# A change to a kernel

A Trainium2 kernel in raw Bass. Each change is traced through the code before it is run; then its result is given, and at the end why.

## The inputs

From the reference program:

~~~python
D_MODEL = 1024
BATCH = 1
SEQ = 256
DEPTH = 4
CHUNK = 64
N_MIXERS = 3
HEAD_DIM = 64
N_HEADS = D_MODEL // HEAD_DIM
D_FF = -(-8 * D_MODEL // (3 * 256)) * 256
RMS_EPS = 1e-6
ROPE_THETA = 10000.0
RW_DECAY_LORA = max(32, int(round(1.8 * D_MODEL ** 0.5 / 32)) * 32)
RW_AAA_LORA = max(32, int(round(1.8 * D_MODEL ** 0.5 / 32)) * 32)
RW_MV_LORA = max(32, int(round(1.3 * D_MODEL ** 0.5 / 32)) * 32)
RW_GATE_LORA = max(32, int(round(0.6 * D_MODEL ** 0.8 / 32)) * 32)
RW_GN_EPS = HEAD_DIM * 1e-5
SB_QBLOCK = 128
DS_TOPK_MAX = 256
DS_IDX_HEADS = 8
DS_IDX_DIM = 64
DS_QBLOCK = CHUNK
DS_IN_WIDTH = 3 * D_MODEL + DS_IDX_HEADS * DS_IDX_DIM + DS_IDX_DIM + DS_IDX_HEADS
N_RWKV = (DEPTH + 2) // 3
N_SB = (DEPTH + 1) // 3
N_DSA = DEPTH // 3
DEPTH_2 = 2
GRID_W = 64
CTX_LEN = 256
EPS = 1e-6
N_MOD = 9
D_FF_2 = 2816
CONV_A_W = 256
CONV_A_K = 3
SGU_W = 256
SGU_GROUPS = 4
SGU_GROUP_W = SGU_W // SGU_GROUPS
CHUNK_2 = 128
DA_HEADS = 4
DA_HEAD_DIM = 64
CONF_W = 256
def setup_inputs(seed=0):
    out = dict(first_inputs(seed))
    for name, value in second_inputs(seed + 1).items():
        if name != "x":
            out[name + "_2"] = value
    return out
def setup_inputs(seed=0):
    import zlib
    import numpy as np
    out = dict(_drawn_inputs(seed))
    spreads = {}
    factors = {'norm_mix': 3.098,
     'norm_ffn': 3.861,
     'rw_w1': 8.0,
     'rw_w2': 8.0,
     'rw_a0': 3.478,
     'rw_v0': 8.0,
     'rw_v1': 3.573,
     'rw_v2': 3.525,
     'rw_k_k': 5.325,
     'rw_k_a': 3.224,
     'rw_ln_w': 7.197,
     'rw_ln_b': 7.513,
     'ds_q_norm': 8.0,
     'ds_k_norm': 8.0,
     'norm_g_2': 4.588,
     'sgu_b_2': 56.1,
     'lam_p_2': 3.077,
     'subln_g_2': 200.0,
     'conf_db_2': 64.0,
     'conf_ln_g_2': 200.0,
     'conf_ln_b_2': 200.0,
     'final_g_2': 23.686}
    for name, (base, spread) in spreads.items():
        noise = np.random.default_rng([zlib.crc32(name.encode()), seed]).standard_normal(out[name].shape)
        drawn = base * np.exp(spread * noise) if base else spread * noise
        out[name] = jnp.asarray(drawn.astype(out[name].dtype))
    for name, factor in factors.items():
        out[name] = (out[name] * factor).astype(out[name].dtype)
    return out
~~~

## The kernel

This version passes the check below. Parts that the changes do not touch are left out, as marked.

~~~python
from contextlib import ExitStack, contextmanager
import numpy as np
import concourse.bass as bass
import concourse.mybir as mybir
F32 = mybir.dt.float32
F32R = mybir.dt.float32r
ACT = mybir.ActivationFunctionType
ALU = mybir.AluOpType
AX_X = mybir.AxisListType.X
P = 128
S = 256
TT = S // P
D = 1024
C = D // P
# ... lines 15 to 20 left out
NCH = S // CHUNK
L_W, L_A, L_G, L_V = 64, 64, 160, 32
# ... lines 23 to 30 left out
RING = 4
# ... lines 32 to 57 left out
    def after(self, eng, sem, n=1):
        have = self.at(eng, sem) + n
        self.start(eng, sem, have)
        if (sem, name_of(eng)) in self.turns:
            i, per = self.turns[sem, name_of(eng)]
            assert have > 0
            return i * per + have
        return have if have > 0 else None
# ... lines 66 to 76 left out
class Projection:
    def __init__(self, name, steps, panels, tokens_out=False, direct=False, by_chunk=False):
# ... lines 79 to 84 left out
        self.tiles = TT if tokens_out else 1 + max(p[4] for p in panels)
        self.body = RING // self.tiles
        self.n_panels = steps * self.pps
        self.n_tiles = 0 if direct else steps * self.tiles
# ... lines 89 to 93 left out
    return Projection(name, C, [(w, 0, 0, 1, 0, operand)], by_chunk=True)
def pair(name, w_a, col_a, kc_a, w_b, col_b, kc_b, n_out, operand_a, operand_b):
    return Projection(name, n_out // P, [(w_a, col_a, 0, kc_a, 0, operand_a), (w_b, col_b, 0, kc_b, 1, operand_b)])
def constants():
# ... lines 98 to 100 left out
    parts = {}
    parts["ident"] = p == f
    parts["headones"] = p // DH == f // DH
# ... lines 104 to 110 left out
    parts["rot_head"] = rot
# ... lines 112 to 118 left out
    parts["rot_axial"] = rot
    inv = (1.0 / (np.float32(10000.0) ** (np.arange(half, dtype=np.float32) / np.float32(half)))).astype(np.float32)
    ang = (np.arange(S, dtype=np.float32)[None, :] * inv[np.arange(P) % half][:, None]).astype(np.float32)
    parts["cos_head"], parts["sin_head"] = np.cos(ang), np.sin(ang)
# ... lines 123 to 126 left out
    parts["cos_axial"], parts["sin_axial"] = np.cos(ang), np.sin(ang)
    parts["earlier"] = np.concatenate([(st * P + p) < t[:, st * P:] for st in range(TT)], axis=1)
    parts["after"] = p > f
    j, i = np.arange(P)[:, None] % CHUNK, np.arange(CHUNK)[None, :]
    parts["before"] = j < i
    parts["upto"] = j <= i
    parts["below"] = j > i
    for lv in range(6):
        b = 2 ** lv
        parts[f"upper{lv}"] = ((j // b) % 2 == 0) & (i // b == j // b + 1)
        parts[f"lower{lv}"] = ((i // b) % 2 == 0) & (j // b == i // b + 1)
    parts["eye64"] = j == i
    parts["carry"] = np.broadcast_to(t % CHUNK != 0, (P, S))
    at, cols, n = {}, [], 0
    for name, a in parts.items():
# ... lines 142 to 146 left out
def vector_rows():
    rows, at, n = [], {}, 0
    for name, k in (("norm_mix", DEPTH), ("norm_ffn", DEPTH), ("rw_mix", 12), ("rw_w0", 2), ("rw_a0", 2),
# ... lines 150 to 163 left out
def build(nc, a, out, CONST_AT):
# ... lines 165 to 168 left out
    ADA_GROUPS = N_MOD * D // ADA_N
    ADA_FIRST = ADA_GROUPS - 4 * NCH
    ADA_SETS = 3
    with ExitStack() as ctx:
# ... lines 173 to 190 left out
        CTX = sb("CTX", C * S)
# ... lines 192 to 207 left out
        W = []
# ... lines 209 to 229 left out
        def vec(name, row, c):
            return VEC_v[:, c, VAT[name] + row:VAT[name] + row + 1]
# ... lines 232 to 234 left out
        after, repeat = counts.after, counts.repeat
# ... lines 236 to 254 left out
        mixed_ready = sem("mixed_ready")
# ... lines 256 to 261 left out
        bank_free = sem("bank_free")
# ... lines 263 to 277 left out
        dve_step = sem("dve_step")
# ... lines 279 to 284 left out
        lora_in = sem("lora_in")
# ... lines 286 to 330 left out
        h_ready = sem("h_ready")
# ... lines 332 to 381 left out
        for layer in range(DEPTH):
            if layer % 3 == 0:
                for j, n in enumerate("rkv"):
                    plan((by_chunk if n == "r" else entire)(f"rw{layer}.{n}", a["rw_w_rkv"][layer // 3, j], A))
                plan(Projection(f"ada{layer // 3}", ADA_GROUPS * RING // ADA_SETS,
                                [(a["w_ada_2"][layer // 3], 0, 0, C, 0, None)], direct=True))
                plan(dense(f"rw{layer}.out", a["rw_w_out"][layer // 3], 0, D, OUT))
# ... lines 389 to 464 left out
        def ada_slot(rnd, j):
            k = rnd % ADA_SETS
            return (raw[j], raw_landed[j]) if k == 0 else (ada_raw[(k - 1) * RING + j], ada_landed[(k - 1) * RING + j])
        def ada_panel_of(rnd, j):
            if rnd < ADA_FIRST:
                return j % ADA_FIRST, rnd * (RING // ADA_FIRST) + j // ADA_FIRST
            quad, quarter = divmod(rnd - ADA_FIRST, RING)
            return ADA_FIRST + RING * quad + j, quarter
        def sp_direct(sp, name):
# ... lines 474 to 477 left out
            for rnd in range(ADA_GROUPS):
                if rnd == 1:
                    sp.wait_ge(panels_done, before)
                for j in range(RING):
                    if rnd == 0:
                        sp.wait_ge(lo_ready, after(sp, lo_ready))
                    elif rnd >= ADA_SETS:
                        sp.wait_ge(direct_used, used + RING * (rnd - ADA_SETS) + j + 1)
                    group, quarter = ada_panel_of(rnd, j)
                    dst, landed = ada_slot(rnd, j)
# ... lines 488 to 559 left out
        def act_prepare(act, host, s):
            if (host, s) in SUMS_AT:
                if host == "ffn3.down":
                    act.wait_ge(x_ready, after(act, x_ready, 4))
                elif host == "mix1c.k":
                    act.wait_ge(bank_free, tiles_of("f11x.down"))
                elif host == "mix0c.d":
                    act.wait_ge(bank_free, tiles_of("f10x.down"))
                elif host == "mix0x.d":
                    act.wait_ge(bank_free, tiles_of("mix0c.o"))
# ... lines 570 to 658 left out
        def dve_residual(dve, name, x, gate=None, between=None):
# ... lines 660 to 674 left out
            dve.wait_ge(bank_free, tiles_of(name))
# ... lines 676 to 680 left out
        def pe_panels(pe, name, fills=1, by_hand=False, chunked=False, chunk_ready=operand_ready, after_first=None):
# ... lines 682 to 689 left out
            def tokens_step(s, j):
                for k, (_, _, k0, nk, _, (oh, ol)) in enumerate(g.panels):
                    slot = (g.p0 + j * g.pps + k) % RING
                    pe.wait_ge(lo_ready, after(pe, lo_ready))
                    for tt in range(TT):
                        if k == 0:
                            free_bank()
                        ps = bank[(g.t0 + j * g.tiles + tt) % RING][:, 0:g.width]
# ... lines 698 to 704 left out
            def step(s, j):
# ... lines 706 to 708 left out
                for k, (_, _, k0, nk, tile, (oh, ol)) in enumerate(g.panels):
                    slot = (g.p0 + j * g.pps + k) % RING
                    ps = bank[(g.t0 + j * g.tiles + tile) % RING]
# ... lines 712 to 746 left out
        def dve_tiles(dve, name, take, per=None, by_hand=False):
            g = G[name]
            def step(s, j):
                dve.wait_ge(panels_done, after(dve, panels_done, g.pps))
                take(s, j, [bank[(g.t0 + j * g.tiles + t) % RING] for t in range(g.tiles)])
# ... lines 752 to 754 left out
            dve.wait_ge(bank_free, tiles_of(name))
# ... lines 756 to 831 left out
        def tiles_of(name):
            return G[name].t0 + G[name].n_tiles
# ... lines 834 to 846 left out
        def act_ffn(act, name):
            f = FFN[name]
            if f.explicit:
                g = G[f"{name}.up"]
                done = sum(x.steps for x in order[:order.index(g)] if x.name.endswith(".up"))
                def silu_of(s, j, k):
                    if k == 0:
                        act.wait_ge(hidden_ready, after(act, hidden_ready))
                        act.activation(silu[j % 2][:, :], bank[(g.t0 + j * g.tiles) % RING][:, 0:S],
# ... lines 856 to 899 left out
        def dve_ffn(dve, name):
# ... lines 901 to 912 left out
            def step(s, j):
                banks = [bank[(g.t0 + j * g.tiles + t) % RING] for t in range(g.tiles)]
# ... lines 915 to 938 left out
            dve.wait_ge(bank_free, tiles_of(f"{name}.up"))
# ... lines 940 to 959 left out
        RW_H, RW_D, RW_XA, RW_XB, RW_R, RW_K, RW_A, RW_CUM, RW_G = W[0], W[1], W[2], CTX, W[3], W[4], W[6], W[7], W[8]
# ... lines 961 to 984 left out
        def lora_parts(layer):
            parts = [("w", RW_XB, lw1, L_W), ("a", RW_XB, la1, L_A)]
            if layer:
                parts.append(("v", RW_XA, lv1, L_V))
            return parts + [("g", RW_XB, lg1, L_G)]
# ... lines 990 to 995 left out
            sp.dma_start(lg2[:, :], a["rw_g2"][j][0:P, :]).then_inc(lora_landed, 16)
            sp.dma_start(lgv2[0:32, :], a["rw_g2"][j][P:L_G, :]).then_inc(lora_landed, 16)
            if j:
                sp.dma_start(lv1[:, :].rearrange("p (c m) -> p c m", m=L_V),
                                            a["rw_v1"][j - 1].rearrange("(c p) m -> p c m", p=P)).then_inc(lora_landed, 16)
                sp.dma_start(lgv2[32:64, :], a["rw_v2"][j - 1]).then_inc(lora_landed, 16)
        def pe_lora(pe, part, first=False):
            pe_lora_in(pe, part, first)
            pe_lora_out(pe, part)
        def pe_lora_in(pe, part, first=False):
            name, x, w1, n = part
            pe.wait_ge(lora_in, after(pe, lora_in))
            if not first:
                pe.wait_ge(lora_taken, after(pe, lora_taken, 4))
            base = {"w": 0, "a": 64, "v": 32, "g": 0}[name]
            m = min(n, P)
            w3 = w1[:, :].rearrange("p (c m) -> p c m", m=n)
            for c in range(C):
                mm = pe.matmul(bank[4][base:base + m, 0:S], w3[:, c, 0:m], x[:, c * S:(c + 1) * S],
                               start=c == 0, stop=c == C - 1)
            if n > P:
                for c in range(C):
                    mm = pe.matmul(bank[5][0:n - P, 0:S], w3[:, c, P:n], x[:, c * S:(c + 1) * S],
                                   start=c == 0, stop=c == C - 1)
# ... lines 1020 to 1031 stand in the diff
                if name == "w":
                    mm = pe.matmul(o, lwa2[0:64, cols], lora_wa[0:64, :], start=True, stop=True)
                elif name == "a":
                    mm = pe.matmul(o, lwa2[64:128, cols], lora_wa[64:128, :], start=True, stop=True)
                elif name == "v":
                    mm = pe.matmul(o, lgv2[32:64, cols], lora_gv[32:64, :], start=True, stop=True)
                else:
                    pe.matmul(o, lg2[:, cols], lora_g[:, :], start=True, stop=False)
                    mm = pe.matmul(o, lgv2[0:32, cols], lora_gv[0:32, :], start=False, stop=True)
                mm.then_inc(lora_out, 1)
        def act_lora(act, part, j):
            act_lora_mid(act, part)
            act_lora_out(act, part, j)
        def act_lora_mid(act, part):
            name = part[0]
            act.wait_ge(lora_mid, after(act, lora_mid))
            if name == "w":
                op = act.activation(lora_wa[0:64, :], bank[4][0:64, 0:S], ACT.Tanh)
            elif name == "a":
                op = act.activation(lora_wa[64:128, :], bank[4][64:128, 0:S], ACT.Copy)
            elif name == "v":
                op = act.activation(lora_gv[32:64, :], bank[4][32:64, 0:S], ACT.Copy)
            else:
# ... lines 1055 to 1065 stand in the diff
                    op = act.activation(o, i, ACT.Copy)
                else:
                    b = vec("rw_v0", 0, t) if name == "v" else vec(f"rw_{name}0", j, t)
                    op = act.activation(o, i, ACT.Sigmoid, bias=b)
                op.then_inc(lora_taken, 1)
        def rw_rstd(c):
            return bank[4 + c % 2][:, S:2 * S]
        def rw_h(c):
            return bank[4 + c % 2][:, 0:S]
        def rw_mixed(c):
            return bank[6 + c % 2][:, 0:S]
        def act_entry(act, layer):
            if layer:
                act_high_parts(act, "rw3", C)
                high_made[0] = 0
                act.wait_ge(sums_ready, after(act, sums_ready))
                act.activation(STD[:, :], bank[4][:, 0:S], ACT.Sqrt, bias=eps[:, 0:1], scale=1.0 / D).then_inc(std_ready, 1)
            tile = act_panels(act, f"rw{layer}.r", by_hand=True)
            def high(c):
                act.wait_ge(mixed_ready, after(act, mixed_ready))
                act.activation(AH_v[:, c, 0:S], rw_mixed(c), ACT.Copy).then_inc(hi_part, 1)
            for c in range(C):
                if layer == 0 and c < RING:
                    act_round(act, order[0], c)
                act.wait_ge(h_ready, after(act, h_ready))
                act.activation(RW_H[:, c * S:(c + 1) * S], rw_h(c), ACT.Copy).then_inc(h_copied, 1)
# ... lines 1092 to 1098 left out
        def pe_entry(pe, layer):
            if layer:
                pe_norm_sums(pe)
            g = G[f"rw{layer}.r"]
# ... lines 1103 to 1117 left out
        def dve_entry(dve, layer):
            if layer:
                dve_low_parts(dve, "rw3", C)
                low_made[0] = 0
                dve.wait_ge(std_ready, after(dve, std_ready))
                dve.reciprocal(rw_rstd(0), STD[:, :]).then_inc(dve_step, 1)
                dve.wait_ge(dve_step, after(dve, dve_step))
                dve.tensor_copy(rw_rstd(1), rw_rstd(0)).then_inc(dve_step, 1)
                dve.wait_ge(dve_step, after(dve, dve_step))
            else:
                dve.wait_ge(rstd_ready, after(dve, rstd_ready))
            for i in range(C + 2):
                if i < C:
                    if i >= 2:
                        dve.wait_ge(mixed_ready, after(dve, mixed_ready))
                    dve.scalar_tensor_tensor(rw_h(i), X[:, i * S:(i + 1) * S], vec("norm_mix", layer, i), rw_rstd(i),
                                             ALU.mult, ALU.mult).then_inc(h_ready, 1)
                if 1 <= i <= C:
                    c, o = i - 1, (i - 1) * S
                    dve.wait_ge(h_copied, after(dve, h_copied))
                    dve.tensor_scalar(RW_D[:, o:o + 1], rw_h(c)[:, 0:1], -1.0, None, ALU.mult)
                    dve.tensor_tensor(RW_D[:, o + 1:o + S], rw_h(c)[:, 0:S - 1], RW_H[:, o + 1:o + S],
                                      ALU.subtract).then_inc(dve_step, 1)
                    dve.wait_ge(dve_step, after(dve, dve_step))
                    if c >= 2:
# ... lines 1143 to 1148 stand in the diff
                    dve.tensor_tensor(AL_v[:, c, :], rw_mixed(c), AH_v[:, c, 0:S], ALU.subtract).then_inc(operand_ready, 1)
            dve.wait_ge(mixed_ready, after(dve, mixed_ready, 2))
            dve.wait_ge(operand_ready, after(dve, operand_ready, 2))
        def dve_take_r(dve, layer):
            dve.wait_ge(panels_done, after(dve, panels_done, C))
            for b in range(RING):
                dve.tensor_copy(RW_R[:, b * 2 * S:(b + 1) * 2 * S], bank[b][:, :]).then_inc(bank_free, 2)
            dve.wait_ge(bank_free, tiles_of(f"rw{layer}.r"))
        def act_rwkv(act, layer):
            j = layer // 3
            parts = lora_parts(layer)
            act_entry(act, layer)
            if layer == 0:
                act_cond(act)
            act_lora(act, parts[0], j)
            act_panels(act, f"rw{layer}.k")
            act_lora(act, parts[1], j)
            if layer:
                act_lora(act, parts[2], j)
            act.wait_ge(bank_free, tiles_of(f"rw{layer}.k"))
            act.wait_ge(lora_in, after(act, lora_in, len(parts)))
            for c in range(C):
                cs, scale = slice(c * S, (c + 1) * S), vec("rw_k_k", j, c)
                act.activation(RW_P[:, cs], RW_K[:, cs], ACT.Copy, scale=scale)
                op = act.activation(RW_B[:, cs], RW_K[:, cs], ACT.Square, scale=scale)
            op.then_inc(keys_ready, 1)
            tile = act_panels(act, f"rw{layer}.v", by_hand=True)
            tile(0)
            act_lora_mid(act, parts[-1])
            tile(1)
            act.wait_ge(lora_taken, after(act, lora_taken, 8 * len(parts)) - 8)
            for c in range(C):
                cs = slice(c * S, (c + 1) * S)
                op = act.activation(RW_T[:, cs], RW_A[:, cs], ACT.Identity, scale=vec("rw_k_a", j, c), bias=KEPT[:, c:c + 1])
            op.then_inc(blend_ready, 1)
            tile(2)
            tile(3)
            act.wait_ge(head_taken, after(act, head_taken))
            act_inverse_root(act, RW_T[:, :])
            act.wait_ge(decay_ready, after(act, decay_ready))
            act.activation(RW_XB[:, :], RW_CUM[:, :], ACT.Exp, scale=DECAY).then_inc(exp_ready, 1)
            act.wait_ge(exp_ready, after(act, exp_ready))
            act.activation(RW_CUM[:, :], RW_CUM[:, :], ACT.Exp, scale=-DECAY).then_inc(exp_ready, 1)
# ... lines 1192 to 1199 stand in the diff
                    act.wait_ge(turned_ready, after(act, turned_ready))
                    act.activation(t, bank[5 + k % 2][:, :], ACT.Copy).then_inc(turned_taken, 1)
                act.wait_ge(rhs_ready, after(act, rhs_ready))
                act.activation(RHS, bank[3][:, :], ACT.Copy).then_inc(rhs_taken, 1)
                for lv in range(1, 6):
                    for h, banks in zip(HALF, INV_BANKS):
                        act.wait_ge(inv_half, after(act, inv_half))
                        act.activation(IT[:, h], banks[0][:, h], ACT.Copy).then_inc(inv_half_taken, 1)
                    if ch == 1 and lv < 5:
                        if lv == 1:
                            act.wait_ge(bonus_gated, after(act, bonus_gated))
                        for c in (2 * lv - 2, 2 * lv - 1):
                            cs = slice(c * S, (c + 1) * S)
                            op = act.activation(RW_G[:, cs], RW_G[:, cs], ACT.Copy, scale=vec("rw_ln_w", layer // 3, c))
                        if lv == 4:
                            op.then_inc(gate_scaled, 1)
                act_ada_rows(act, ADA_BANK, 4)
                for h, banks in zip(HALF, INV_BANKS):
                    act.wait_ge(sol_ready, after(act, sol_ready))
                    act.activation(SOL[:, h], banks[0][:, h], ACT.Copy, scale=-1.0).then_inc(sol_taken, 1)
                act_ada_place(act, layer // 3, ADA_BANK, ADA_FIRST + 4 * ch, 4)
            out_panels = G[f"rw{layer}.out"]
            pairs = [slice(2 * p * S, 2 * (p + 1) * S) for p in range(4)]
            def squared_pair(p):
# ... lines 1224 to 1245 left out
            act_panels(act, f"rw{layer}.out")
        def pe_ada_half(pe, rnd, half, ps):
            for j in range(RING):
                group, quarter = ada_panel_of(rnd, j)
                row = group if group < ADA_FIRST else (group - ADA_FIRST) % RING
                data, landed = ada_slot(rnd, j)
                if half == 0:
                    pe.wait_ge(landed, after(pe, landed, 16))
                c = quarter * (ADA_ROWS // P) + half
                mm = pe.matmul(ps[32 * row:32 * row + 32, :], cond[:, 32 * c:32 * c + 32], data[:, half * ADA_N:(half + 1) * ADA_N],
                               start=c == 0, stop=c == C - 1)
                if half == ADA_ROWS // P - 1:
                    mm.then_inc(direct_used, 1)
        def pe_ada_turn(pe, ps, groups):
            n = 32 * groups
            pe.wait_ge(ada_rows, after(pe, ada_rows))
            for k in range(ADA_N // P):
                mm = pe.transpose(ps[:, k * P:k * P + n], ada_tok[0:n, k * P:(k + 1) * P], const("ident")[0:n, 0:n])
            mm.then_inc(ada_turned, 1)
        def act_ada_rows(act, ps, groups):
            act.wait_ge(direct_used, after(act, direct_used, RING * groups))
            act.activation(ada_tok[0:32 * groups, :], ps[0:32 * groups, :], ACT.Copy).then_inc(ada_rows, 1)
        def act_ada_place(act, l, ps, first, groups):
            act.wait_ge(ada_turned, after(act, ada_turned))
            k = ADA_N // P
            o = both[l][:, first * k * 2:(first + groups) * k * 2].rearrange("p (g k s) -> p g k s", k=k, s=2)
            for g in range(groups):
                op = act.activation(o[:, g], ps[:, :].rearrange("p (k m) -> p k m", k=k)[:, :, 32 * g:32 * g + 2], ACT.Copy)
            op.then_inc(ada_ready, 1)
# ... lines 1275 to 1281 stand in the diff
            return ada_round
        def pe_scan(pe, layer):
            V = rw_values(layer)
            halves = [[(c, slice(DH * hh, DH * hh + DH)) for c in range(C // 2 * h, C // 2 * (h + 1)) for hh in range(2)]
                      for h in range(2)]
            heads = halves[0] + halves[1]
            visits = [0]
            def fill():
                ch, v = visits[0] // VISITS, visits[0] % VISITS
                visits[0] += 1
                if v in ADA_VISITS:
                    if ch and v == 0:
                        pe.wait_ge(ada_ready, after(pe, ada_ready))
                    n = ADA_VISITS.index(v)
                    pe_ada_half(pe, ADA_FIRST + RING * ch + n // 2, n % 2, ADA_BANK)
                elif v == VISITS - 4:
                    pe_ada_turn(pe, ADA_BANK, 4)
            pe.wait_ge(scan_in, after(pe, scan_in))
            pe.wait_ge(ada_ready, after(pe, ada_ready))
            for ch in range(NCH):
                def tok(t, c, r):
                    return t[r, c * S + ch * CHUNK:c * S + (ch + 1) * CHUNK]
                def sq(t, c, r):
                    return t[r, c * DH:(c + 1) * DH]
                for k, (l, r_) in enumerate(((RW_B, RW_P), (RW_P, RW_B), (RW_C, RW_P), (RW_B, RW_Q), (RW_C, RW_Q))):
# ... lines 1307 to 1365 left out
        def pe_rwkv(pe, layer):
            parts = lora_parts(layer)
            pe_entry(pe, layer)
            if layer == 0:
                pe_small_tables(pe)
            pe.wait_ge(lora_landed, after(pe, lora_landed, 16 * (9 if layer else 7)))
            pe_lora(pe, parts[0], first=True)
            pe_panels(pe, f"rw{layer}.k")
            pe_lora(pe, parts[1])
            tile = pe_panels(pe, f"rw{layer}.v", by_hand=True)
            if layer:
                pe_lora_in(pe, parts[2])
            tile(0)
            if layer:
                pe_lora_out(pe, parts[2])
            pe_lora_in(pe, parts[-1])
            tile(1)
            if layer == 0:
                pe.wait_ge(const_rest_landed, after(pe, const_rest_landed, 16))
            pe.wait_ge(lora_act, after(pe, lora_act))
            pe_heads(pe, const("headones"), RW_B, ready=keys_ready)
            for s in range(2, 6):
                tile(s)
            pe_heads(pe, const("headones"), RW_B)
# ... lines 1390 to 1398 stand in the diff
            pe_scan(pe, layer)
            pe.wait_ge(centre_made, after(pe, centre_made))
            for p in range(4):
                if p % 2 == 0:
                    pe.wait_ge(head_in, after(pe, head_in))
                for c in range(2):
                    cs = slice((2 * p + c) * S, (2 * p + c + 1) * S)
                    mm = pe.matmul(CENTRED[p][:, c * S:(c + 1) * S], CENTRE[:, :], RW_Y[:, cs], start=True, stop=True)
                mm.then_inc(centred, 1)
            for p in range(4):
                pe.wait_ge(centre_squares, after(pe, centre_squares))
                for c in range(2):
                    cs = slice((2 * p + c) * S, (2 * p + c + 1) * S)
                    mm = pe.matmul(SPREAD[p][:, c * S:(c + 1) * S], const("headones"), RW_B[:, cs], start=True, stop=True)
                mm.then_inc(spread_ready, 1)
            pe.wait_ge(centred_taken, after(pe, centred_taken, 4))
            pe_first_tiles(pe, f"rw{layer}.out", FIRST_TILES)
            tile = pe_panels(pe, f"rw{layer}.out", by_hand=True, chunked=True)
            for s in range(FIRST_TILES, C):
                tile(s)
        def dve_scan(dve, layer):
            def masked(dst, src, mask):
                return dve.tensor_tensor(dst.rearrange("p (c t) -> p c t", t=DH), src.rearrange("p (c t) -> p c t", t=DH),
                                         const(mask).unsqueeze(1).to_broadcast([P, dst.shape[1] // DH, DH]), ALU.mult)
# ... lines 1423 to 1427 left out
            for ch in range(NCH):
# ... lines 1429 to 1441 left out
                for lv in range(1, 6):
# ... lines 1443 to 1450 left out
                    if ch == 0 and lv < 5:
                        if lv == 1:
                            dve.wait_ge(lora_taken, after(dve, lora_taken, 8))
                        for c in (2 * lv - 2, 2 * lv - 1):
                            cs = slice(c * S, (c + 1) * S)
                            op = dve.scalar_tensor_tensor(RW_BONUS[:, cs], RW_BONUS[:, cs], vec("rw_ln_b", layer // 3, c),
# ... lines 1457 to 1463 left out
                for k, h in enumerate(HALF):
                    dve.wait_ge(chunk_out, after(dve, chunk_out))
                    cs = slice(k * C // 2, (k + 1) * C // 2)
                    y = dve.tensor_copy(v3(RW_Y)[:, cs, ch * CHUNK:(ch + 1) * CHUNK],
                                        OUT_BANKS[k][:, h].rearrange("p (c t) -> p c t", t=CHUNK))
                    if ch == NCH - 1:
                        y.then_inc(head_in, 1)
                        continue
                    src = STATE_BANKS[k][:, h]
                    if ch:
                        dve.tensor_tensor(STATE[:, h], STATE[:, h], src, ALU.add).then_inc(dve_step, 1)
                        dve.wait_ge(dve_step, after(dve, dve_step))
                        src = STATE[:, h]
                    dve.tensor_tensor(STATE[:, h].rearrange("p (c t) -> p c t", t=DH), src.rearrange("p (c t) -> p c t", t=DH),
                                      wend[:, cs, ch:ch + 1].to_broadcast([P, C // 2, DH]), ALU.mult).then_inc(state_ready, 1)
                    dve.wait_ge(state_ready, after(dve, state_ready))
            dve.wait_ge(head_in, after(dve, head_in, 2))
        def dve_rwkv(dve, layer):
            j = layer // 3
            V = rw_values(layer)
            dve_entry(dve, layer)
            def mixed(k, dst):
                for c in range(C):
                    cs = slice(c * S, (c + 1) * S)
# ... lines 1488 to 1494 stand in the diff
            if layer == 0:
                dve_small_tables(dve)
            dve_take_r(dve, layer)
            split(dve, RW_XA)
            dve.wait_ge(lora_mid, after(dve, lora_mid))
            mixed(4, RW_XB).then_inc(lora_in, 1)
            dve.wait_ge(lora_in, after(dve, lora_in))
            op = mixed(2, RW_XA)
            if layer:
                op.then_inc(lora_in, 1)
                dve.wait_ge(lora_in, after(dve, lora_in))
            else:
                op.then_inc(dve_step, 1)
                dve.wait_ge(dve_step, after(dve, dve_step))
            dve_tiles(dve, f"rw{layer}.k", take_copy(dve, RW_K))
            split(dve, RW_XA)
            dve.wait_ge(lora_mid, after(dve, lora_mid))
            row = VAT["rw_k_a"] + j
            dve.tensor_scalar(KEPT[:, :].unsqueeze(2), VEC_v[:, :, row:row + 1], -1.0, 1.0, ALU.mult, ALU.add)
            mixed(5, RW_XB).then_inc(lora_in, 1)
            dve.wait_ge(lora_in, after(dve, lora_in))
            kk, b, t = RW_P, RW_B, RW_T
            def blended_value(s, j, banks):
                o, first, ps = V[:, s * S:(s + 1) * S], VF[:, s * S:(s + 1) * S], banks[0][:, 0:S]
# ... lines 1519 to 1523 left out
            tile = dve_tiles(dve, f"rw{layer}.v", blended_value if layer else take_copy(dve, V), by_hand=True)
            dve.wait_ge(lora_taken, after(dve, lora_taken, 24 if layer else 16))
            tile(0)
            if layer == 0:
                dve.wait_ge(const_rest_landed, after(dve, const_rest_landed, 16))
            for c in range(C):
                cs = slice(c * S, (c + 1) * S)
                op = dve.tensor_tensor_scan(RW_CUM[:, cs], const("carry"), RW_CUM[:, cs], 0.0, ALU.mult, ALU.add)
            op.then_inc(decay_ready, 1)
            dve.wait_ge(decay_ready, after(dve, decay_ready))
            tile(1)
            dve.wait_ge(blend_ready, after(dve, blend_ready))
            dve.tensor_tensor(RW_K[:, :], t[:, :], RW_K[:, :], ALU.mult).then_inc(dve_step, 1)
            dve.wait_ge(dve_step, after(dve, dve_step))
            dve_heads(dve, lambda s, ps: dve.tensor_scalar(t[:, s], ps, KK_MIN, None, ALU.max)).then_inc(head_taken, 1)
            dve.wait_ge(head_taken, after(dve, head_taken))
            for c in range(C):
                cs = slice(c * S, (c + 1) * S)
                op = dve.scalar_tensor_tensor(b[:, cs], RW_R[:, cs], vec("rw_r_k", j, c), RW_K[:, cs], ALU.mult, ALU.mult)
            op.then_inc(head_in, 1)
            dve.wait_ge(head_in, after(dve, head_in))
            tile(2)
            tile(3)
            tile(4)
            dve.wait_ge(root_ready, after(dve, root_ready))
# ... lines 1549 to 1560 stand in the diff
            dve.wait_ge(exp_ready, after(dve, exp_ready))
            g64 = [x[:, :].rearrange("p (g t) -> p g t", t=CHUNK) for x in (kk, RW_CUM)]
            dve.tensor_tensor(g64[0][:, :, 1:CHUNK], g64[0][:, :, 1:CHUNK], g64[1][:, :, 0:CHUNK - 1], ALU.mult)
            dve.tensor_copy(WEND[:, :].unsqueeze(2), g64[1][:, :, CHUNK - 1:CHUNK])
            dve.tensor_tensor(RW_Q[:, :], RW_R[:, :], RW_CUM[:, :], ALU.mult)
            dve.tensor_tensor(RW_C[:, :], RW_K[:, :], RW_XB[:, :], ALU.mult)
            dve.tensor_tensor(b[:, :], b[:, :], RW_XB[:, :], ALU.mult).then_inc(scan_in, 1)
            dve.wait_ge(scan_in, after(dve, scan_in))
            dve_scan(dve, layer)
            yc = RW_P
            pairs = [slice(2 * p * S, 2 * (p + 1) * S) for p in range(4)]
            dve.wait_ge(gate_scaled, after(dve, gate_scaled))
            for p in range(4):
                dve.wait_ge(centre_squares, after(dve, centre_squares))
                dve.tensor_tensor(yc[:, pairs[p]], CENTRED[p][:, :], RW_G[:, pairs[p]], ALU.mult).then_inc(centred_taken, 1)
            dve.wait_ge(centred_taken, after(dve, centred_taken, 4))
            def low(p):
                dve.wait_ge(hi_part, after(dve, hi_part))
                dve.tensor_tensor(OUTL[:, pairs[p]], SPREAD[p][:, :], OUTH[:, pairs[p]], ALU.subtract).then_inc(operand_ready, 2)
            for p in range(4):
                dve.wait_ge(root_ready, after(dve, root_ready))
                dve.tensor_tensor(SPREAD[p][:, :], SPREAD[p][:, :], yc[:, pairs[p]], ALU.mult).then_inc(dve_step, 1)
                dve.wait_ge(dve_step, after(dve, dve_step))
                dve.tensor_tensor(SPREAD[p][:, :], SPREAD[p][:, :], RW_BONUS[:, pairs[p]], ALU.add).then_inc(y_gated, 1)
                if p:
# ... lines 1586 to 1588 left out
            dve_residual(dve, f"rw{layer}.out", X)
# ... lines 1590 to 1603 left out
        def pe_sb(pe):
# ... lines 1605 to 1639 left out
            for st in range(G["sb.v"].steps):
                tile(st)
                if st == 1:
                    pe.wait_ge(bank_free, tiles_of("sb.k"))
                    for hd in pairs[0]:
                        scores(hd)
            for g, pair_ in enumerate(pairs):
                if g == 0:
                    for hd in pair_:
                        later(hd)
                    pe.wait_ge(bank_free, tiles_of("sb.v"))
# ... lines 1651 to 1694 left out
        def dve_sb(dve, layer):
            dve_norm(dve, X, lambda c: vec("norm_mix", layer, c), W[0])
# ... lines 1697 to 1769 left out
        def pe_ds(pe):
# ... lines 1771 to 1806 left out
                    index(2 * st - 4)
                    index(2 * st - 3)
            tile = pe_panels(pe, "ds.k", fills=0, by_hand=True)
            for st in range(C):
                tile(st)
                if st == 4:
                    pe_heads(pe, const("rot_head"), DS_SINE["q"])
                if st == 5:
                    square_sums(DS_SQ["q"])
            def scores(hd):
                r, c = head_rows(hd)
                if hd >= 2:
                    pe.wait_ge(logit_ready, after(pe, logit_ready))
                for qt in range(TT):
                    mm = pe.matmul(bank[4 + hd % 2][:, qt * S:(qt + 1) * S], DS_Q[r, c * S + qt * P:c * S + (qt + 1) * P],
                                   DS_K[r, c * S:(c + 1) * S], start=True, stop=True)
                mm.then_inc(ds_z_ready, 1)
            tile = pe_panels(pe, "ds.v", fills=0, by_hand=True)
            for st in range(G["ds.v"].steps):
                tile(st)
                if st == 0:
                    pe_heads(pe, const("rot_head"), DS_SINE["k"])
                if st == 1:
                    square_sums(DS_SQ["k"])
                if st == 2:
# ... lines 1832 to 1838 stand in the diff
                    for st in range(TT):
                        mm = pe.transpose(bank[6 + hd % 2][:, st * S + qt * P:st * S + (qt + 1) * P],
                                          DS_L[hd % 4][:, qt * S + st * P:qt * S + (st + 1) * P], const("ident"))
                mm.then_inc(att_turned, 1)
            def output(hd):
                r, c = head_rows(hd)
                pe.wait_ge(att_turned_taken, after(pe, att_turned_taken))
                if hd % 2 == 0 and hd >= 4:
                    pe.wait_ge(heads_taken, after(pe, heads_taken))
                for st in range(TT):
                    mm = pe.matmul(bank[c % 2][r, 0:S], DS_V[:, st * D + hd * DH:st * D + (hd + 1) * DH],
                                   DS_PT[hd % 2][:, st * S:(st + 1) * S], start=st == 0, stop=st == TT - 1)
                mm.then_inc(heads_out, 1)
            for hd in range(H):
# ... lines 1853 to 1858 stand in the diff
            pe.wait_ge(logit_ready, after(pe, logit_ready, 2))
            pe.wait_ge(heads_taken, after(pe, heads_taken, 2))
            pe_panels(pe, "ds.out", chunked=True)
        def act_ds(act):
            act_norm(act, X, W[0])
            act_panels(act, "ds.qi")
            def squares_of(n):
                g = G[f"ds.{n}"]
                def square(st, j, k):
                    act.activation(DS_SQ[n][:, st * S:(st + 1) * S], bank[(g.t0 + j * g.tiles) % RING][:, 0:S],
                                   ACT.Square).then_inc(ds_squared, 1)
                return square
            def inverse_norms():
                for k in range(4):
                    act.wait_ge(ds_sums, after(act, ds_sums))
                    act.activation(bank[4 + k][:, :], bank[4 + k][:, :], ACT.Ln, bias=eps[:, 0:1],
                                   scale=1.0 / DH).then_inc(act_step, 1)
                for k in range(4):
                    act.wait_ge(act_step, after(act, act_step))
                    act.activation(bank[4 + k][:, :], bank[4 + k][:, :], ACT.Exp, scale=-0.5).then_inc(ds_roots, 1)
            def index(hd):
                act.wait_ge(idx_ready, after(act, idx_ready))
                o = bank[4 + hd % 4][:, :]
                act.activation(o, o, ACT.Relu).then_inc(idx_act, 1)
            tile = act_panels(act, "ds.q", squares_of("q"), by_hand=True)
# ... lines 1884 to 1920 left out
        def dve_ds(dve, layer):
            dve_norm(dve, X, lambda c: vec("norm_mix", layer, c), W[0])
# ... lines 1923 to 1987 left out
            dve.wait_ge(bank_free, tiles_of("ds.qi"))
# ... lines 1989 to 2003 left out
            dve.wait_ge(bank_free, tiles_of("ds.q"))
# ... lines 2005 to 2013 left out
            dve.wait_ge(bank_free, tiles_of("ds.k"))
# ... lines 2015 to 2073 left out
        def table_view(name):
            t = a[name]
            if name == "rw_mix":
# ... lines 2077 to 2239 left out
        def norm_ffn_gain(layer):
            return lambda c: vec("norm_ffn", layer, c)
        for layer in range(DEPTH):
# ... lines 2243 to 2357 left out
        def pe_diff(pe, s):
            parts = keys_of(s)
            nkt = TT * len(parts)
            def scores(u):
# ... lines 2362 to 2364 left out
                for m in range(2):
                    r = slice(DA_D * m, DA_D * m + DA_D)
                    for k, (keys, _) in enumerate(parts):
# ... lines 2368 to 2375 left out
            def output(u):
# ... lines 2377 to 2380 left out
                for kt in range(nkt):
                    v = parts[kt // TT][1]
# ... lines 2383 to 2516 left out
        def act_mix(act, l, s):
# ... lines 2518 to 2523 left out
            act.wait_ge(bank_free, tiles_of(f"{pre}.d"))
# ... lines 2525 to 2527 left out
            act.wait_ge(bank_free, tiles_of(f"{pre}.ab"))
            u_v = AB[:, 6 * S:10 * S]
            act.activation(u_v, u_v, ACT.Gelu_apprx_tanh).then_inc(glu_ready, 1)
            def gated(b, by_hand=False):
                g = G[f"{pre}.{b}out"]
                def gate(st, j, k):
                    if k == 1:
# ... lines 2535 to 2537 left out
                        act.activation(silu[j % 2][:, :], bank[(g.t0 + j * g.tiles + 1) % RING][:, 0:S],
# ... lines 2539 to 2599 left out
        def dve_mix(dve, l, s):
            pre = f"mix{l}{s}"
            k_dst, v_dst = (KC, VC) if s == "c" else (DK, DV)
            if (l, s) not in FULL:
# ... lines 2604 to 2611 left out
                dve.wait_ge(bank_free, tiles_of(f"{pre}.v"))
# ... lines 2613 to 2660 left out
            dve.wait_ge(bank_free, tiles_of(f"{pre}.ab"))
# ... lines 2662 to 2734 left out
            dve.wait_ge(bank_free, tiles_of(f"{pre}.v"))
# ... lines 2736 to 2822 left out
        def act_second(act):
# ... lines 2824 to 2833 left out
            act.wait_ge(bank_free, tiles_of("mix1x.o"))
            act_ffn_all(act, "f21x")
            act.wait_ge(bank_free, tiles_of("f21x.down"))
            act_norm(act, X)
        def pe_second(pe):
# ... lines 2839 to 2850 left out
            pe.wait_ge(bank_free, tiles_of("f21x.down"))
            pe_turn_out(pe, W[7])
        def dve_second(dve):
# ... lines 2854 to 2864 left out
            dve_norm(dve, X, lambda c: vec("final_g_2", 0, c), W[7], to_operand=False)
# ... lines 2866 to 2869 left out
        FIRST = [f"rw{0}", "sb", "ds", f"rw{3}"]
# ... lines 2871 to 2898 left out
        def _(act):
            act_setup(act)
            act_rwkv(act, 0)
            act.wait_ge(bank_free, tiles_of("rw0.out"))
            act_ffn_all(act, "ffn0")
            act.wait_ge(bank_free, tiles_of("ffn0.down"))
            act_sb(act)
            act.wait_ge(bank_free, tiles_of("sb.out"))
            act_ffn_all(act, "ffn1")
            act.wait_ge(bank_free, tiles_of("ffn1.down"))
            act_ds(act)
            act.wait_ge(bank_free, tiles_of("ds.out"))
            act_ffn_all(act, "ffn2")
            act.wait_ge(bank_free, tiles_of("ffn2.down"))
            act_rwkv(act, 3)
            act.wait_ge(bank_free, tiles_of("rw3.out"))
# ... lines 2915 to 2953 left out
~~~

## The check

Each version is built for the chip and then run in the instruction-level simulator with its race detector on. The run must end, and the outputs must be finite and agree with the reference within bounds. A version can fail by a data race, a semaphore race, a deadlock, NaN or inf, wrong values, a read of memory that it has not written, or a refusal by the build. The simulator fills memory that was never written with NaN and refuses most reads of bytes that still belong to an earlier tile. The race detector takes semaphore waits and drains, with what follows from them, as order. Queue order serves between TensorE's matmuls and transposes, except in the row-tile case below; on another engine it does not order a compute instruction's write after an earlier compute instruction's read, whatever the distance. It also counts as data races, when nothing orders them, two engines on one PSUM bank and 32-partition quadrant, reads included; two matmuls from different row tiles of one tiling mode into one bank and quadrant; and two Pool instructions in which different Q7 cores both read or both write the same 16 partitions, the cores being counted from each operand's start partition. A wait on an engine's compute instruction covers its earlier compute instructions. Most reads of SBUF or PSUM bytes last written under another tensor's name are refused, padding included.

## Change 1, to the kernel above

~~~diff
--- before.py
+++ after.py
@@ -1020,12 +1020,12 @@
             mm.then_inc(lora_mid, 1)
         def lora_banks(name):
             return bank[1:4] if name == "g" else bank[4:8]
-        def pe_lora_out(pe, part, act_known=False):
+        def pe_lora_out(pe, part, act_known=False, tiles=range(C)):
             name = part[0]
             banks = lora_banks(name)
             if not act_known:
                 pe.wait_ge(lora_act, after(pe, lora_act))
-            for t in range(C):
+            for t in tiles:
                 if t >= len(banks):
                     pe.wait_ge(lora_taken, after(pe, lora_taken))
                 o, cols = banks[t % len(banks)][:, 0:S], slice(t * P, (t + 1) * P)
@@ -1055,11 +1055,11 @@
                 act.activation(lora_g[:, :], bank[4][:, 0:S], ACT.Sigmoid)
                 op = act.activation(lora_gv[0:32, :], bank[5][0:32, 0:S], ACT.Sigmoid)
             op.then_inc(lora_act, 1)
-        def act_lora_out(act, part, j):
+        def act_lora_out(act, part, j, tiles=range(C)):
             name = part[0]
             dst = {"w": RW_CUM, "a": RW_A, "v": RW_XA, "g": RW_G}[name]
             banks = lora_banks(name)
-            for t in range(C):
+            for t in tiles:
                 act.wait_ge(lora_out, after(act, lora_out))
                 o, i = dst[:, t * S:(t + 1) * S], banks[t % len(banks)][:, 0:S]
                 if name == "g":
@@ -1143,6 +1143,13 @@
                         dve.wait_ge(operand_ready, after(dve, operand_ready))
                     dve.scalar_tensor_tensor(rw_mixed(c), RW_D[:, o:o + S], vec("rw_mix", 2 * layer, c), rw_h(c),
                                              ALU.mult, ALU.add).then_inc(mixed_ready, 1)
+                    op = dve.scalar_tensor_tensor(RW_XB[:, o:o + S], RW_D[:, o:o + S], vec("rw_mix", 2 * layer + 3, c), rw_h(c),
+                                                  ALU.mult, ALU.add)
+                    if c == C - 1:
+                        op.then_inc(lora_in, 1)
+                    else:
+                        op.then_inc(dve_step, 1)
+                        dve.wait_ge(dve_step, after(dve, dve_step))
                 if i >= 2:
                     c = i - 2
                     dve.wait_ge(hi_part, after(dve, hi_part))
@@ -1192,8 +1199,9 @@
             act.wait_ge(exp_ready, after(act, exp_ready))
             for s in range(4, C):
                 tile(s)
+            act_lora_out(act, parts[-1], j, range(0, C // 2))
             act_ada_rows(act, bank[0], ADA_FIRST)
-            act_lora_out(act, parts[-1], j)
+            act_lora_out(act, parts[-1], j, range(C // 2, C))
             act_ada_place(act, layer // 3, bank[0], 0, ADA_FIRST)
             for ch in range(NCH):
                 for k, t in enumerate((VT, BT, CT)):
@@ -1275,7 +1283,7 @@
         def pe_ada_start(pe, layer):
             for slot in range(RING):
                 counts.start(pe, raw_landed[slot], 16 * G[f"ada{layer // 3}"].p0 // RING)
-            pe.wait_ge(bank_free, tiles_of(f"rw{layer}.v"))
+            pe.wait_ge(bank_free, tiles_of(f"rw{layer}.v") - RING + 1)
             def ada_round(rnd):
                 for half in range(2):
                     pe_ada_half(pe, rnd, half, bank[0])
@@ -1390,9 +1398,12 @@
             for s in range(6, C):
                 tile(s)
             ada_round = pe_ada_start(pe, layer)
-            for rnd in range(ADA_FIRST):
+            ada_round(0)
+            pe.wait_ge(bank_free, tiles_of(f"rw{layer}.v"))
+            pe_lora_out(pe, parts[-1], act_known=True, tiles=range(0, C // 2))
+            for rnd in range(1, ADA_FIRST):
                 ada_round(rnd)
-            pe_lora_out(pe, parts[-1], act_known=True)
+            pe_lora_out(pe, parts[-1], act_known=True, tiles=range(C // 2, C))
             pe_ada_turn(pe, bank[0], ADA_FIRST)
             pe.wait_ge(lora_taken, after(pe, lora_taken, 3))
             pe.wait_ge(bonus_ready, after(pe, bonus_ready))
@@ -1488,7 +1499,6 @@
                     op = dve.scalar_tensor_tensor(dst[:, cs], RW_D[:, cs], vec("rw_mix", 6 * j + k, c), RW_H[:, cs],
                                                   ALU.mult, ALU.add)
                 return op
-            mixed(3, RW_XB).then_inc(lora_in, 1)
             dve.wait_ge(lora_in, after(dve, lora_in))
             mixed(1, RW_XA).then_inc(dve_step, 1)
             dve.wait_ge(dve_step, after(dve, dve_step))
@@ -1549,12 +1559,12 @@
             dve.tensor_tensor(kk[:, :], kk[:, :], t[:, :], ALU.mult).then_inc(dve_step, 1)
             dve.wait_ge(dve_step, after(dve, dve_step))
             tile(5)
+            tile(6)
+            tile(7)
+            dve.wait_ge(bank_free, tiles_of(f"rw{layer}.v"))
             dve.wait_ge(head_sums, counts.at(dve, head_sums) + C // 2)
             dve.tensor_tensor(b[:, :], kk[:, :], RW_A[:, :], ALU.mult).then_inc(dve_step, 1)
             dve.wait_ge(dve_step, after(dve, dve_step))
-            tile(6)
-            tile(7)
-            dve.wait_ge(bank_free, tiles_of(f"rw{layer}.v"))
             dve_heads(dve, lambda s, ps: dve.tensor_tensor(RW_BONUS[:, s], ps, V[:, s], ALU.mult)).then_inc(bonus_ready, 1)
             dve.wait_ge(lora_mid, after(dve, lora_mid, len(lora_parts(layer)) - 2))
             dve.wait_ge(exp_ready, after(dve, exp_ready))
@@ -1832,7 +1842,6 @@
                     pe.wait_ge(head_in, after(pe, head_in))
                     scores(0)
                     scores(1)
-            pe.wait_ge(bank_free, tiles_of("ds.v"))
             def turn(hd):
                 pe.wait_ge(att_ready, after(pe, att_ready))
                 for qt in range(TT):
@@ -1853,6 +1862,8 @@
                 if hd + 2 < H:
                     scores(hd + 2)
                 turn(hd)
+                if hd == 1:
+                    pe.wait_ge(bank_free, tiles_of("ds.v"))
                 if hd:
                     output(hd - 1)
             output(H - 1)
~~~

### Trace

1. Hunks in order.
- `pe_lora_out` and `act_lora_out` take `tiles`: banks 1-3 or 4-7, `lora_out`, `lora_taken`.
- `dve_entry` writes `RW_XB` (the buffer `CTX`) chunk by chunk from `rw_h(c)` in PSUM bank 4 or 5. It increments `dve_step`, and at the last chunk `lora_in`.
- `act_rwkv` places gate tiles 0-3 before `act_ada_rows` and 4-7 after it.
- `pe_ada_start` waits `tiles_of(v) - RING + 1`, that is minus 3.
- `pe_rwkv` runs round 0, the full `bank_free` wait, gate tiles 0-3, the other rounds, then gate tiles 4-7.
- `dve_rwkv` drops `mixed(3, RW_XB)`, and moves `tile(6)`, `tile(7)` and the `bank_free` wait ahead of the `head_sums` wait and `b = kk * RW_A`.
- `pe_ds` moves the `ds.v` `bank_free` wait to `hd == 1`, before `output(0)`.

2. Gate tile counts. For "g", `lora_banks` gives banks 1, 2, 3. On PE, tiles 0, 1, 2 have no wait. Tile 3 (bank 1) waits for one `lora_taken`, so tile 0 is read. The second call has `t` = 4..7, all at or above 3. Tile 4 (bank 2) waits for the second, so tile 1 is read; tile 5 (bank 3) the third; tile 6 (bank 1) the fourth, which is tile 3; tile 7 (bank 2) the fifth, which is tile 4. Five waits, then `after(pe, lora_taken, 3)`, make eight. The total matches the old single loop, and every bank is read before it is rewritten.

3. Can the gate split deadlock? PE tile 3 needs ACT to finish tile 0. ACT reaches it after `tile(4..7)` of v, whose work lies before that point on PE too. ACT then needs `lora_out` 1..4, which PE issues before round 1. `act_ada_rows` waits for `direct_used` of all first rounds. PE issues those before gate tiles 4-7, and nothing in round 1 waits on ACT's later half. PE tile 7 needs ACT's tile 4, which lies after `act_ada_rows`, already satisfiable. `pe_ada_turn` then waits for `ada_rows`. No cycle.

4. Does ACT write `RW_G` too early? It now precedes `act_ada_rows`, but ACT waits `lora_out`, and PE issued that after `pe.wait_ge(bank_free, tiles_of(v))`. The only DVE work no longer behind that count is `b = kk * RW_A`, on `RW_B`, `RW_P` and `RW_A`. `RW_A` is `W[6]`, `RW_G` is `W[8]`; `RW_B` and `RW_P` are scan operands while the gate is kept for the end, so they cannot be its storage. Closed.

5. Bank 0 in round 0. v has 8 tiles, tile s in `bank[(t0+s) % 4]`. With t0 a multiple of 4, as 8+8 for r and k gives in layer 0, bank 0 holds tiles 0 and 4. The wait value is t0 + 8 - 4 + 1 = t0 + 5: tiles 0..4 taken. That is exactly the last use of bank 0. Tiles 5, 6, 7 sit in banks 1, 2, 3, and DVE may read those while PE writes bank 0: different banks, so the collision rule of the Trainium skill's PSUM page is not met. Layer 3's t0 depends on plan lines left out; `body = RING // tiles` points to ring-aligned projections, but it is not proved. Banks 1-3 are first written by the gate after the full wait.

6. Accumulation in bank 0. Round 0 writes groups 0 and 1 at partitions 0-31 and 32-63 if `ADA_FIRST` is 2. Each starts with `start=c == 0`, in its own quadrant. Gate matmuls between rounds go to banks 1-3, so their `start` clears only those banks' bits, as the PSUM page says of the zero region. The partial sums survive.

7. New `RW_XB` operation. Row `2 * layer + 3` is 3 for layer 0 and 9 for layer 3; the removed call used `6 * j + 3`, which is 3 and 9. `rw_h(c)` holds the value ACT copied into `RW_H`, in float32. The inputs are SBUF `RW_D` and one PSUM tensor, which is legal on VectorE. `RW_D` is covered by the `dve_step` wait just before it.

8. Is `rw_h(c)` overwritten under the new read? Chunk 0 is read at i = 1; `rw_h(2)` in the same bank 4 is written at i = 2. The existing `mixed_ready` wait covers only the earlier read, but the new `dve.wait_ge(dve_step, ...)` follows the new read. The middle chunk 3 is alike. Chunk 7 has no such wait, but no `rw_h(9)` is written. ACT's copy of `rw_h(i)` meanwhile uses the other bank, and the copy of c has finished by `h_copied`. No conflict.

9. `lora_in` is now earlier, before the last `AL_v` subtraction. Can PE overwrite an entry bank? The first matmul of "w" writes bank 4, whose `rw_h(6)` and rstd reads are all behind the increment. `pe_lora_out` then writes banks 4-7, where `rw_mixed(6)` and `rw_mixed(7)` live in 6 and 7. ACT's reads precede its `lora_act`. DVE's last read is the subtraction that increments `operand_ready`. PE has to use `AL_v` chunk 7 in the r projection inside `pe_entry` before `pe_lora`; its waits there are left out, but that operand cannot be consumed without that order. Closed on this.

10. The count of `lora_in`: one increment replaces one, and `dve.wait_ge(lora_in, after(dve, lora_in))` stays. PE's wait covers earlier DVE writes of `RW_XB`. Does an earlier user of `CTX` still read it? In layer 3 DVE first waits `std_ready`, which follows `sums_ready` from PE, so earlier PE and ACT reads are behind. In layer 0 it follows `rstd_ready`; the setup is left out.

11. DVE reorder. PE issues `tile(5)`, `pe_heads(RW_B)`, `tile(6)`, `tile(7)`. The old code waited for all four `head_sums` before `dve_heads` took any, so PE's sums do not need DVE's later consumption. DVE's tiles 6 and 7 therefore have panels. The write of `b` still follows the `head_sums` wait, so PE's reads of `RW_B` are finished. `scan_in` comes later and covers `b`. `counts.at` does not advance the count, so `dve_heads` is unchanged.

12. `pe_ds`. At hd = 0: scores(2), turn(0). At hd = 1: scores(3), turn(1), wait, output(0). Only `output` writes `bank[c % 2]`, banks 0 and 1, and reads `DS_V`. Turns write banks 6 and 7, scores 4 and 5. Do banks 6 and 7 still have k-norm readers? `scores(0)` waits `head_in` after the k rotations and sums; making `DS_K` needs those banks read, and `att_ready` follows the scores. The producer of `head_in` is left out, yet `DS_K` must be complete there. A later PE wait adds no cycle, as DVE's v tiles need no output.

13. Weighing. No certain fault is found. The riskiest new access is the read of `rw_h(c)` in PSUM, closed by the added `dve_step` wait; next is bank 0 in round 0, closed by the count t0 + 5. Left open are layer 3's bank alignment and the unseen setup users of `CTX`, either of which would give a data race. The forecast is a pass.

Verdict before the run: it passes the check (chance of passing: 82 in 100).

### Result

The version passed the check.

## Why change 1 passed

A near version failed with a data race:

~~~text
RaceCondition: Single-core race (core 0)
WRITE(bank4) without proper synchronization with prior op READ(bank4) which is DVE instruction #18, but this WRITE is only synchronized with DVE instructions through #17.
Prior Instruction I-34575 : DVE TensorScalarPtr out=[dt.float32@CTX_70_set:[[2048, 128], [1, 256]]] in=[dt.float32@W1_85_set:[[2048, 128], [1, 256]], dt.float32@VEC_73_set+269:[[2560, 128], [1, 1]], dt.float32@bank4_set:[[512, 128], [1, 256]]] op0=AluOpType.mult reverse0=False op1=AluOpType.add reverse1=False apply_transpose=False is_tensor_scalar_addr=False is_scalar_tensor_tensor=True is_tensor_tensor_scan=False negate_second_output=False 
[cut]
~~~

From that version to this one:

~~~diff
--- before.py
+++ after.py
@@ -1148,4 +1148,7 @@
                     if c == C - 1:
                         op.then_inc(lora_in, 1)
+                    else:
+                        op.then_inc(dve_step, 1)
+                        dve.wait_ge(dve_step, after(dve, dve_step))
                 if i >= 2:
                     c = i - 2
~~~

The riskiest place is the new read of `rw_h(c)` when `RW_XB` is formed. `rw_h(c)` is `bank[4 + c % 2][:, 0:S]`, so `rw_h(c + 2)`, written one trip later, lands on the same columns.

That write waits only on `mixed_ready`. The increment belongs to the `rw_mixed(c)` operation, which stands before the new read. It therefore covers one DVE instruction too few.

In this version every chunk but the last adds `op.then_inc(dve_step, 1)` and `dve.wait_ge(dve_step, after(dve, dve_step))`. DVE thus waits on the read itself before the next `rw_h`. The last chunk needs no such wait, because `if i < C:` ends the writes; it increments `lora_in`.

The near version lacks exactly that `else:`. Its message names DVE instruction #18, I-34575, which reads W1, VEC and bank4 and writes CTX, all but VEC without an offset: the new operation at chunk 0. The write to bank4 is ordered only through #17, likely `rw_mixed(0)`. The writer is cut from the message; it is likely `rw_h(2)`.

The rule comes from the check: on an engine other than TensorE, queue order does not order a compute instruction's write after an earlier compute instruction's read. The other moves hold in the printed counts: the gate's five `lora_taken` waits plus 3 make 8, and `tiles_of(v) - RING + 1` covers v tiles 0 to 4, where bank 0 is ring-aligned.

On a chip. No chip run of this version is shown, and a pass in the simulator leaves that open.

The trace in hindsight. The forecast was right. Step 8 decided it: it saw that `mixed_ready` "covers only the earlier read" and that the added `dve_step` wait covers the new one, which the near version's #17 and #18 bear out.

Step 5 left layer 3's bank alignment open, and step 10 the setup users of `CTX`; the pass settles both for the simulator only. Steps 9 and 12 rested on left-out lines for the waits in `pe_entry` and the producer of `head_in`. Step 4 inferred the storage of `RW_B` and `RW_P` from their use, and step 6 took `ADA_FIRST` as 2 conditionally.

To carry over. When a second VectorE read of a rotating PSUM buffer is added after the instruction whose semaphore guards its reuse, and VectorE itself makes the buffer's next write, check that a wait on the new read or on a later compute instruction of that engine, or an explicit drain, stands before that write.
